# A change to a kernel

A Trainium2 kernel in Tile. Each change is traced through the code before it is run; then its result is given, and at the end why.

## The inputs

From the reference program:

~~~python
D_MODEL = 1024
BATCH = 1
SEQ = 1024
DEPTH = 1
DEC_BATCH = 1
DEC_SEQ = 64
PAST_LEN = 1024
CHUNK = 64
Q_BLOCK = 128
HG_KEY_DIM = 128
N_HG_HEADS = D_MODEL // HG_KEY_DIM
HG_VAL_DIM = D_MODEL // N_HG_HEADS
DA_HEAD_DIM = 64
N_DA_HEADS = D_MODEL // (2 * DA_HEAD_DIM)
DA_V_DIM = 2 * DA_HEAD_DIM
D_FF = 128 * ((8 * D_MODEL // 3 + 127) // 128)
CONV_WIDTH = 3
LN_EPS = 1e-5
DEEPNORM_ALPHA = (2 * DEPTH) ** 0.25
DEEPNORM_BETA = (8 * DEPTH) ** -0.25
DA_SCALE = DA_HEAD_DIM ** -0.5
HG_QK = N_HG_HEADS * HG_KEY_DIM
HG_V = N_HG_HEADS * HG_VAL_DIM
DA_QK = N_DA_HEADS * 2 * DA_HEAD_DIM
DA_V = N_DA_HEADS * DA_V_DIM
IN_SPLITS = (HG_QK, HG_QK, HG_V, HG_V, DA_QK, DA_QK, DA_V, D_MODEL, D_MODEL)
IN_WIDTH = sum(IN_SPLITS)
kernel_name = "hgrn2_diffattn_streaming_encoder_step"
~~~

The reference program's inputs, by name, type and shape:

~~~text
x_prompt: float32 [1, 1024, 1024]
x_sample: float32 [1, 64, 1024]
cache_k: float32 [1, 1, 1024, 8, 128]
cache_v: float32 [1, 1, 1024, 8, 128]
state_hgrn: float32 [1, 1, 8, 128, 128]
state_ffn_conv: float32 [1, 1, 2, 5632]
w_in: float32 [1, 1024, 9216]
hg_lb_logits: float32 [2, 1024]
hg_norm_g: float32 [1, 128]
da_lambda_q1: float32 [1, 64]
da_lambda_k1: float32 [1, 64]
da_lambda_q2: float32 [1, 64]
da_lambda_k2: float32 [1, 64]
da_subln_g: float32 [1, 128]
w_br_hg: float32 [1, 1024, 1024]
w_br_da: float32 [1, 1024, 1024]
w_out: float32 [1, 1024, 1024]
ln1_g: float32 [1, 1024]
ln1_b: float32 [1, 1024]
w_up: float32 [1, 1024, 5632]
conv_w: float32 [1, 3, 5632]
conv_b: float32 [1, 5632]
w_down: float32 [1, 2816, 1024]
ln2_g: float32 [1, 1024]
ln2_b: float32 [1, 1024]
~~~

## The kernel

This version passes the check below. Parts that the changes do not touch are left out, as marked.

~~~python
from contextlib import ExitStack
import numpy as np
import concourse.bass as bass
import concourse.bacc as bacc
import concourse.tile as tile
from concourse import mybir
from concourse.bass_utils import run_bass_kernel_spmd
F32 = mybir.dt.float32
F32R = mybir.dt.float32r
I32 = mybir.dt.int32
AF = mybir.ActivationFunctionType
ALU = mybir.AluOpType
AX = mybir.AxisListType
PSUM = bass.MemoryType.PSUM
DRAM = bass.MemoryType.DRAM
TCK = {"schedule_with_timeline_sim": True}
P = 128
D = 1024
KT = D // P
TP = 1024
TS = 64
T = TP + TS
H = 8
DFF = 2816
NF = DFF // P
EPS = 1e-5
ALPHA = 2.0 ** 0.25
LAM_INIT = 0.2
SUBG = 1.0 - LAM_INIT
# ... lines 30 to 35 stand in the diff
def ceil_even(n):
    return n + (n & 1)
class K:
    def __init__(self, tc, a, o, dbg=None):
        self.tc, self.nc, self.a, self.o = tc, tc.nc, a, o
        self.dbg = dbg or {}
        self.uid = 0
    def nm(self, s):
        self.uid += 1
        return f"{s}_{self.uid}"
    def load_w(self, src, kt=KT):
        nc = self.nc
# ... lines 48 to 63 stand in the diff
        nc = self.nc
        ps = pool.tile([P, 512], F32, tag="mm", name=self.nm("mm"))
        n = len(xh)
        for k in range(n):
            hi, lo = w[k]
            ops = ((hi, xh[k]), (hi, xl[k]), (lo, xh[k]))
# ... lines 70 to 78 stand in the diff
        self.ident = cp.tile([P, P], F32, name="ident")
        nc.sync.dma_start(self.ident, a["c_ident"])
    def setup_params(self, cp, pp):
        nc, a = self.nc, self.a
        self.eps = cp.tile([P, 1], F32, name="eps")
        nc.gpsimd.memset(self.eps, EPS)
        self.scc = cp.tile([P, 1], F32, name="scc")
        nc.gpsimd.memset(self.scc, SC)
        self.mhalf = cp.tile([P, 1], F32, name="mhalf")
        nc.gpsimd.memset(self.mhalf, -0.5)
        self.ones_v = cp.tile([P, P], F32R, name="ones_v")
        self.ones_d = cp.tile([P, P], F32, name="ones_d")
        self.ones_1 = tmp = cp.tile([P, P], F32, name="ones_1")
# ... lines 92 to 94 left out
        self.par = cp.tile([P, 320], F32, name="par")
        with ExitStack() as es:
# ... lines 97 to 108 left out
            offs, groups, cur, off = [], [[]], 0, 0
# ... lines 110 to 129 left out
            par = self.par
# ... lines 131 to 149 left out
            for i in (1, 2):
# ... lines 151 to 156 left out
                s = sp.tile([P, 1], F32, name=f"ls{i}")
                nc.vector.tensor_reduce(s, pr, AX.X, ALU.add)
                nc.scalar.activation(s, s, AF.Exp)
                es_.append(s)
            d = sp.tile([P, 1], F32, name="lamd")
            nc.vector.tensor_tensor(d, es_[0], es_[1], ALU.subtract)
            self.nlam = cp.tile([P, 1], F32, name="nlam")
            nc.vector.tensor_scalar(self.nlam, d, LAM_INIT, -1.0, ALU.add, ALU.mult)
            nc.vector.tensor_scalar(self.nlam, self.nlam, 2.0 ** 100, -2.0 ** 100, ALU.min, ALU.max)
# ... lines 166 to 177 stand in the diff
              for ci, (c0, cw) in enumerate(CHUNKS)]
        self.x = [([xh[:, k, :] for k in range(KT)], [xl[:, k, :] for k in range(KT)]) for xh, xl in xs]
        w = None
        for i in range(9):
            n = P if i < 8 else TS
            src = a["x_prompt"][0, i * P:(i + 1) * P] if i < 8 else a["x_sample"][0]
            tag, nb = (("P", 2), ("kn", 1), ("st", 1), ("oT", 1), ("vn", 2), ("X", 2))[(0, 1, 2, 3, 0, 4, 4, 5, 5)[i]]
            xn = hp.tile([P, D], F32, tag=tag, name=f"xn{i}", bufs=nb)
            nc.sync.dma_start(xn[:n], src)
# ... lines 187 to 191 left out
            for (c0, cw), (xh, xl) in zip(CHUNKS, xs):
                b, e = max(i * P, c0), min(i * P + n, c0 + cw)
                if b < e:
                    src, sl = ps[:, :, b - i * P:e - i * P], slice(b - c0, e - c0)
# ... lines 196 to 200 left out
        for (c0, cw), (xh, xl) in zip(CHUNKS, self.x):
# ... lines 202 to 205 left out
    def to_natural(self, pp, src, dst, tag="x"):
# ... lines 207 to 215 left out
    def hgrn(self, h, mm, sc, xs, hp, w0=None):
# ... lines 217 to 219 left out
        V, S, G = nc.vector, nc.scalar, nc.gpsimd
# ... lines 221 to 223 left out
        def ev(dst, eng):
            def f(c0, cw, ps):
                (S.copy if eng == 0 else V.tensor_copy)(dst[:, c0:c0 + cw], ps)
# ... lines 227 to 247 left out
        def lvl(B):
            hb = B // 2
            n = 8 if B == P else T // B
            X = hp.tile([P, T], F32, tag="X", name=self.nm("X"), bufs=2)
# ... lines 252 to 256 left out
            Pt = hp.tile([P, T], F32, tag="P", name=self.nm("P"), bufs=2)
# ... lines 258 to 264 left out
            if B == 64:
                for ch in range(8):
                    sl = slice(ch * 64, ch * 64 + 64)
# ... lines 268 to 271 left out
                for i in range(2):
                    sl = slice(i * hb, (i + 1) * hb)
# ... lines 274 to 277 left out
            for ch in range(8):
                st = Pt[:, ch * P:ch * P + m]
# ... lines 280 to 296 left out
        for B in (P,) + LEVELS:
            lvl(B)
        X = hp.tile([P, T], F32, tag="X", name=self.nm("X"), bufs=2)
# ... lines 300 to 302 left out
        Qp = hp.tile([P, T], F32, tag="P", name=self.nm("Qp"), bufs=2)
        S.activation(Qp, X, AF.Exp)
        S.activation(X, X, AF.Exp, scale=-1.0)
        G.tensor_tensor(X, X, k, ALU.mult)
        V.tensor_tensor(Qp, Qp, q, ALU.mult)
        for g in range(2):
            ps = sc.tile([P, 4, P], F32, tag="sc", name=self.nm("bs"))
            for i in range(4):
                sl = slice((g * 4 + i) * P, (g * 4 + i + 1) * P)
# ... lines 312 to 321 left out
        kn = hp.tile([P, 9, P], F32, tag="kn", name=f"kn{h}", bufs=1)
# ... lines 323 to 325 left out
        Qb = hp.tile([P, T], F32, tag="P", name=self.nm("Qb"), bufs=2)
# ... lines 327 to 335 left out
        st = hp.tile([P, 10, P], F32, tag="st", name=f"st{h}", bufs=1)
# ... lines 337 to 345 left out
        last = None
        for g in range(3):
            ops = xs.tile([P, 512], F32, tag="x", name=self.nm("o"))
            n, m = (4, P) if g < 2 else (1, TS)
            for i in range(n):
                ch = g * 4 + i
                dst = ops[:, i * P:i * P + m]
                s0 = st[:, max(ch - 1, 0), :] if g < 2 else st[:, 8, :]
# ... lines 354 to 362 left out
        sq = hp.tile([P, T], F32, tag="X", name=f"sq{h}", bufs=2)
        S.activation(sq, oT, AF.Square)
        sh = hp.tile([P, T], F32R, tag="sh", name=f"sh{h}", bufs=1)
        sl_ = hp.tile([P, T], F32R, tag="sl", name=f"sl{h}", bufs=1)
        G.tensor_copy(sh, sq)
        G.tensor_tensor(sl_, sq, sh.bitcast(F32), ALU.subtract)
        for c0, cw in CHUNKS:
            ms = xs.tile([P, 512], F32, tag="x", name=self.nm("ms"))
# ... lines 371 to 373 left out
        S.activation(sq, sq, AF.Exp, scale=-0.5)
# ... lines 375 to 377 left out
    def gates(self, mm, gp, js):
        nc = self.nc
        for j in js:
            def ev(c0, cw, ps, j=j):
# ... lines 382 to 385 left out
    def rms_out(self, av, n, m, rsc, yT, c0, dp, xs):
        nc = self.nc
        V, S, G = nc.vector, nc.scalar, nc.gpsimd
# ... lines 389 to 399 left out
        ps = xs.tile([P, 512], F32, tag="x", name=self.nm("yt"))
# ... lines 401 to 403 left out
    def da_prep(self, h, mm, dp):
# ... lines 405 to 407 left out
        V, S, G = nc.vector, nc.scalar, nc.gpsimd
        def ev(dst, scale=None):
            def f(c0, cw, ps):
                if scale is None:
                    S.copy(dst[:, c0:c0 + cw], ps)
                else:
                    S.mul(dst[:, c0:c0 + cw], ps, scale)
            return f
        def st(name, shape=(P, T)):
            return dp.tile(list(shape), F32, tag="st", name=f"{name}{h}", bufs=3)
        kT = st("kT")
        self.proj(mm, self.wcols(w, 5120 + c), self.x, ev(kT))
        B = []
        for hf in range(2):
            b = dp.tile([P, 2, 512], F32R, tag="B", name=self.nm("B"), bufs=4)
            kl = dp.tile([P, 512], F32R, tag="KL", name=self.nm("KL"), bufs=1)
            sl = slice(hf * 512, hf * 512 + 512)
# ... lines 425 to 434 left out
        kn = st("kn", (P, 9, P))
# ... lines 436 to 440 left out
        A = [None] * 4
        for hf in (3, 2, 1, 0):
            t = dp.tile([P, 2, 2, 256], F32R, tag="A", name=self.nm("A"), bufs=5)
            sl = slice(hf * 256, hf * 256 + 256)
# ... lines 445 to 468 left out
            ps = mm.tile([P, 512], F32, tag="mm", name=self.nm("ckt"))
# ... lines 470 to 477 left out
    def da_attend(self, h, prep, sc, xs, avp, dp):
        nc, o = self.nc, self.o
        c = h * P
        V, S, G = nc.vector, nc.scalar, nc.gpsimd
        A, B, vn, cv, kd, qb = prep
        yT = self.yTp.tile([P, T], F32, tag="yT", name=f"yT{h}", bufs=1)
# ... lines 484 to 486 left out
        for i in range(7, -1, -1):
# ... lines 488 to 525 left out
            for g in range((i + 4) // 4):
# ... lines 527 to 531 left out
                S.copy(wT[:, g * 4:g * 4 + nb, :], ps[:, :nb * P].rearrange("p (n e) -> p n e", e=P))
            for kb in range(i + 1):
                with ExitStack() as es:
                    if self.last_av is not None:
                        es.enter_context(self.tc.issue_after(self.last_av.ins))
                    self.last_av = nc.tensor.matmul(av[:, i % n4, :], wT[:, kb, :], vn[:, kb, :],
                                                    start=(kb == 0), stop=(kb == i))
            if i == n4:
# ... lines 540 to 549 stand in the diff
        A, B, vn, cv, kd, qb = prep
        pss = [sc.tile([P, 1024], F32, tag="sc", name=self.nm("sd")) for _ in range(2)]
        regs = [pss[0][:, 0:512], pss[0][:, 512:1024], pss[1][:, 0:64]]
        for t, r in zip(kd, regs):
            for i, (x, y) in enumerate(((0, 0), (0, 1), (1, 0))):
                nc.tensor.matmul(r, qb[:, x, :], t[:, y, :], start=(i == 0), stop=(i == 2))
        s = dp.tile([P, 8], F32, tag="smd", name=self.nm("smd"), bufs=2)
# ... lines 557 to 561 left out
        S.activation(E, pss[0], AF.Exp, bias=s[:, 2:3], accum_out=s[:, 3:4])
# ... lines 563 to 573 left out
        ps = xs.tile([P, 512], F32, tag="x", name=self.nm("wtd"))
# ... lines 575 to 577 left out
        ps = xs.tile([P, 512], F32, tag="x", name=self.nm("wtd2"))
        nc.tensor.transpose(ps[:64, :64], E2[:64, :], self.ident[:64, :64])
        S.copy(wT[:64, 8, :], ps[:64, :64])
# ... lines 581 to 584 left out
        self.rms_out(av[:64, :P].rearrange("p (n e) -> p n e", n=1), 1, 64, self.scc[:64], yT, TP, dp, xs)
    def load_parts(self, scr, pool, tag):
        nc = self.nc
        hs, ls = [], []
        for k in range(KT):
# ... lines 590 to 629 stand in the diff
                nc.tensor.matmul(var[:n, i:i + 1], x[:, b:b + n], self.ones_d[:, 0:1], start=(j == 0),
                                 stop=(j == len(sums) - 1))
        rs = lp.tile([P, 2, 3], F32, tag="rs", name=self.nm("rs"), bufs=2)
        rb = pp.tile([P, 512], F32, tag="mm", name=self.nm("rb"))
        full = cw // P
        for n, i0, i1 in ((P, 0, full), (cw % P, full, len(blocks))):
            if i0 < i1:
                V.tensor_scalar(rs[:n, 0, i0:i1], var[:n, i0:i1], EPS, None, ALU.add)
# ... lines 638 to 656 stand in the diff
        top = ExitStack()
        with top:
            dr = top.enter_context(tc.tile_pool(name="scr", bufs=1, space=DRAM))
            def scratch(name, rows):
                if name in self.dbg:
                    return self.dbg[name]
                return dr.tile([rows, T], F32, name=name)
            self.s_x = scratch("s_x", D)
            self.s_yh = scratch("s_yh", D)
            self.s_yd = scratch("s_yd", D)
            self.s_g = scratch("s_g", 2 * D)
            self.s_a = scratch("s_a", D)
            self.s_r = scratch("s_r", D)
# ... lines 670 to 678 stand in the diff
                with ExitStack() as es:
                    hp = es.enter_context(tc.tile_pool(name="hg", bufs=1, side="right", reuse_waits="tile"))
                    mm = es.enter_context(tc.tile_pool(name="mm_h", bufs=3, space=PSUM))
                    with tc.tile_pool(name="xps", bufs=2, space=PSUM) as xps, \
                            tc.tile_pool(name="rps", bufs=1, space=PSUM) as rps:
                        w0 = self.load_x(xp, hp, xps)
                        self.setup_params(cp, rps)
                    sc = es.enter_context(tc.tile_pool(name="sc_h", bufs=3, space=PSUM, reuse_waits="tile"))
                    xs = es.enter_context(tc.tile_pool(name="x_h", bufs=2, space=PSUM, reuse_waits="tile"))
# ... lines 688 to 695 left out
                    for i in range(2):
                        t = hp.tile([P, 9, P], F32, name=f"att{i}")
                        G.memset(t, 0.0)
                        self.att.append(t)
                    for h in range(self.dbg.get("nh", H) if stop != 2 else 0):
                        self.hgrn(h, mm, sc, xs, hp, w0 if h == 0 else None)
            if stop < 2:
                return
            mm = top.enter_context(tc.tile_pool(name="mm_d", bufs=2, space=PSUM, reuse_waits="tile"))
            es, pes = ExitStack(), ExitStack()
# ... lines 706 to 714 stand in the diff
                    self.gates(mm, gp, range(g, g + GATES[h]))
                    g += GATES[h]
                if h == 0:
                    self.store_x(gp)
                prep = self.da_prep(h, mm, dp)
                self.da_attend(h, prep, sc, xs, avp, dp)
            if stop >= 3:
                self.gates(mm, gp, range(g, 16))
# ... lines 723 to 733 stand in the diff
            if stop >= 5:
                self.ffn()
            else:
                self.hx.close()
    def br_hg(self, mm, gp):
        nc, a = self.nc, self.a
        V, S = nc.vector, nc.scalar
        CW = CHUNKS[0][1]
# ... lines 742 to 749 stand in the diff
                    hi = ys[ci % 2].tile([P, CW], F32R, tag=f"h{k}", name=self.nm("yhh"))
                    lo = ys[ci % 2].tile([P, CW], F32R, tag=f"l{k}", name=self.nm("yhl"))
                    raw = lo[:, :cw].bitcast(F32)
                    nc.sync.dma_start(raw, self.s_yh[k * P:(k + 1) * P, c0:c0 + cw])
                    S.copy(hi[:, :cw], raw)
                    V.tensor_tensor(lo[:, :cw], raw, hi[:, :cw].bitcast(F32), ALU.subtract)
                    hs.append(hi)
                    ls.append(lo)
                for j in range(KT):
                    if j % 4 == 0:
                        g = yp.tile([P, 4, CW], F32, tag="gb", name=self.nm("gb"), bufs=2)
                        src = self.s_g[j * P:(j + 4) * P, c0:c0 + cw].rearrange("(j p) t -> p j t", p=P)
                        nc.sync.dma_start(g[:, :, :cw], src)
                        S.activation(g[:, :, :cw], g[:, :, :cw], AF.Sigmoid)
                    ps = self.proj_chunk(mm, self.load_w(self.wcols(a["w_br_hg"][0], j * P)), hs, ls, cw)
# ... lines 765 to 897 stand in the diff
        ft = dx.enter_context(tc.tile_pool(name="ft", bufs=1, side="right", reuse_waits="tile"))
        for i, name in ((0, "conv_prompt"), (2, "conv_sample")):
            ps = lnp.tile([P, 512], F32, tag="mm", name=self.nm("cst"))
            nc.tensor.transpose(ps[:88, :P], cst[:, i:i + 2, :].rearrange("p r j -> p (r j)"), self.ident)
            t = ft.tile([P, P], F32, tag="cso", name=self.nm("cso"), bufs=2)
            V.tensor_copy(t[:88], ps[:88, :P])
            nc.sync.dma_start(o[name][0, 0].rearrange("r (j p) -> (r j) p", p=P), t[:88])
        gb = ft.tile([P, 2, D], F32, name="gb2")
        for i, name in enumerate(("ln2_g", "ln2_b")):
# ... lines 907 to 925 stand in the diff
            for j in range(KT):
                ps = mm.tile([P, 512], F32, tag="mm", name=self.nm("mm"))
                for g0, gn in ((0, 8), (8, 8), (16, 6)):
                    src = wd[g0 * P:(g0 + gn) * P, j * P:(j + 1) * P].rearrange("(k p) c -> p k c", p=P)
                    w = self.load_w(src, gn)
                    for k in range(gn):
                        f = g0 + k
                        hi, lo = w[k]
                        for i, (l, r) in enumerate(((hi, ah), (hi, al), (lo, ah))):
# ... lines 935 to 940 left out
                ps = lnp.tile([P, 3, P], F32, tag="mm", name=self.nm("yt"))
# ... lines 942 to 945 left out
            for i, (r, n) in enumerate(rows):
# ... lines 947 to 949 left out
                sq = ft.tile([P, D], F32, tag="sq", name=self.nm("sq"), bufs=1)
                S.activation(sq[:n], y, AF.Square, bias=m[:, 9:10], accum_out=m[:, 10:11])
                G.tensor_scalar(m[:, 10:11], m[:, 10:11], 1.0 / D, EPS, ALU.mult, ALU.add)
                G.tensor_tensor(m[:, 11:12], m[:, 10:11], self.mhalf[:n], ALU.pow)
                yo = ft.tile([P, D], F32, tag="yo", name=self.nm("yo"), bufs=2)[:n]
                V.scalar_tensor_tensor(yo, y, m[:, 9:10], gb[:n, 0], ALU.add, ALU.mult)
                V.scalar_tensor_tensor(yo, yo, m[:, 11:12], gb[:n, 1], ALU.mult, ALU.add)
                t0 = c0 + r
                k = min(n, TP - t0)
                nc.sync.dma_start(o["y_prompt"][0, t0:t0 + k], yo[:k])
# ... lines 960 to 967 stand in the diff
_OUTS = [("y_prompt", (1, TP, D)), ("y_sample", (1, TS, D)), ("k_prompt", (1, 1, TP, H, P)),
         ("v_prompt", (1, 1, TP, H, P)), ("hgrn_prompt", (1, 1, H, P, P)), ("conv_prompt", (1, 1, 2, 2 * DFF)),
         ("k_sample", (1, 1, TS, H, P)), ("v_sample", (1, 1, TS, H, P)), ("hgrn_sample", (1, 1, H, P, P)),
         ("conv_sample", (1, 1, 2, 2 * DFF))]
def constants():
    s = np.arange(P)[:, None]
    lv = []
    for B in LEVELS[1:]:
        col = np.arange(64)[None, :] // (B // 2)
# ... lines 977 to 991 left out
~~~

## The check

Each version is built for the chip and then run in the instruction-level simulator with its race detector on. The run must end, and the outputs must be finite and agree with the reference within bounds. A version can fail by a data race, a semaphore race, a deadlock, NaN or inf, wrong values, a read of memory that it has not written, or a refusal by the build. The simulator fills memory that was never written with NaN and refuses most reads of bytes that still belong to an earlier tile. Tile gives a tile its slot at its first write; tiles of one tag take their slots in the order in which the code first writes them, while other ready work may be reordered; a deadlock over slots is found when the kernel is built.

## Change 1, to the kernel above

~~~diff
--- before.py
+++ after.py
@@ -30,6 +30,10 @@
 NEG = -1e30
 SC = 2.0 ** -32
 CHUNKS = ((0, 364), (364, 362), (726, 362))
+QW = T // 4
+QUARTERS = tuple((i * QW, QW) for i in range(4))
+PRODUCTS = (("1", "a11", "b11"), ("5", "s1", "t1"), ("6", "s2", "t2"), ("2", "a12", "b21"), ("7", "s3", "t3"),
+            ("3", "s4", "b22"), ("4", "a22", "t4"))
 LEVELS = (64, 32, 16)
 BASE = 8
 GATES = (3, 1, 1, 2, 2, 2, 2, 2)
@@ -48,16 +52,99 @@
         out = []
         for k0 in range(0, kt, 4):
             kn = min(4, kt - k0)
-            wp, wb = self.wps[self.wi % len(self.wps)]
-            self.wi += 1
-            raw = wp.tile([P, 4, P], F32, tag="wraw", name=self.nm("wraw"), bufs=wb)
+            raw = self.wtile("wraw", F32)
             nc.sync.dma_start(raw[:, :kn, :], src[:, k0:k0 + kn, :])
-            hi = wp.tile([P, 4, P], F32R, tag="whi", name=self.nm("whi"), bufs=wb)
-            lo = wp.tile([P, 4, P], F32R, tag="wlo", name=self.nm("wlo"), bufs=wb)
-            nc.scalar.copy(hi[:, :kn, :], raw[:, :kn, :])
-            nc.vector.tensor_tensor(lo[:, :kn, :], raw[:, :kn, :], hi[:, :kn, :].bitcast(F32), ALU.subtract)
-            out += [(hi[:, k, :], lo[:, k, :]) for k in range(kn)]
+            out += self.split_w(raw, kn)
         return out
+    def wtile(self, tag, dt):
+        pools = self.wps[tag]
+        i = self.wi[tag] = self.wi.get(tag, -1) + 1
+        wp, wb = pools[i % len(pools)]
+        return wp.tile([P, 4, P], dt, tag=tag, name=self.nm(tag), bufs=wb)
+    def split_w(self, raw, kn=4):
+        nc = self.nc
+        hi, lo = self.wtile("whi", F32R), self.wtile("wlo", F32R)
+        nc.scalar.copy(hi[:, :kn, :], raw[:, :kn, :])
+        nc.vector.tensor_tensor(lo[:, :kn, :], raw[:, :kn, :], hi[:, :kn, :].bitcast(F32), ALU.subtract)
+        return [(hi[:, k, :], lo[:, k, :]) for k in range(kn)]
+    def seven_weights(self, w, c1, c2):
+        nc = self.nc
+        G = nc.gpsimd
+        raw = {}
+        for n, k0, c in (("a11", 0, c1), ("a21", 0, c2), ("a22", 4, c2), ("a12", 4, c1)):
+            raw[n] = self.wtile("wraw", F32)
+            nc.sync.dma_start(raw[n], w[k0 * P:(k0 + 4) * P, c:c + P].rearrange("(k p) c -> p k c", p=P))
+        out = {"a11": self.split_w(raw["a11"])}
+        s1 = self.wtile("wsum", F32)
+        G.tensor_tensor(s1, raw["a21"], raw["a22"], ALU.add)
+        out["s1"] = self.split_w(s1)
+        s2 = self.wtile("wsum", F32)
+        G.tensor_tensor(s2, s1, raw["a11"], ALU.subtract)
+        out["s2"] = self.split_w(s2)
+        out["a12"] = self.split_w(raw["a12"])
+        s3 = self.wtile("wsum", F32)
+        G.tensor_tensor(s3, raw["a11"], raw["a21"], ALU.subtract)
+        out["s3"] = self.split_w(s3)
+        s4 = self.wtile("wsum", F32)
+        G.tensor_tensor(s4, raw["a12"], s2, ALU.subtract)
+        out["s4"] = self.split_w(s4)
+        out["a22"] = self.split_w(raw["a22"])
+        return out
+    def seven_tokens(self, za, zb, tile):
+        nc = self.nc
+        V, S, G = nc.vector, nc.scalar, nc.gpsimd
+        (b11, b21), (b12, b22) = za, zb
+        out = {}
+        def split(n, z, eng=V):
+            hi, lo = tile(n + "h"), tile(n + "l")
+            S.copy(hi, z)
+            eng.tensor_tensor(lo, z, hi.bitcast(F32), ALU.subtract)
+            out[n] = [(hi[:, k, :], lo[:, k, :]) for k in range(4)]
+        split("b11", b11)
+        t1 = b11
+        G.tensor_tensor(t1, b12, b11, ALU.subtract)
+        split("t1", t1)
+        split("b22", b22)
+        t3 = b12
+        G.tensor_tensor(t3, b22, b12, ALU.subtract)
+        t2 = b22
+        G.tensor_tensor(t2, b22, t1, ALU.subtract)
+        split("t2", t2)
+        split("b21", b21)
+        split("t3", t3)
+        t4 = b21
+        G.tensor_tensor(t4, b21, t2, ALU.subtract)
+        split("t4", t4)
+        return out
+    def seven_products(self, lanes, tmp):
+        nc = self.nc
+        V, S = nc.vector, nc.scalar
+        st = [{} for _ in lanes]
+        for n, wn, xn in PRODUCTS:
+            for (w, x, put), d in zip(lanes, st):
+                bank = {"1": "A", "2": "A", "5": "C", "3": "C"}.get(n, "B")
+                first = bank not in d
+                if first:
+                    d[bank] = self.mm.tile([P, 512], F32, tag="mm", name=self.nm("mm"))
+                ps = d[bank][:, :QW]
+                for k in range(4):
+                    (hi, lo), (xh, xl) = w[wn][k], x[xn][k]
+                    for i, (l, r) in enumerate(((hi, xh), (hi, xl), (lo, xh))):
+                        nc.tensor.matmul(ps, l, r, start=(first and k == 0 and i == 0), stop=(k == 3 and i == 2),
+                                         skip_group_check=not first)
+                if n in "156":
+                    t = d[n] = tmp.tile([P, QW], F32, tag=f"p{n}", name=self.nm("p" + n), bufs=2)
+                    if n == "1":
+                        S.copy(t, ps)
+                    else:
+                        V.tensor_tensor(t, ps, d["1"], ALU.add)
+                    continue
+                row, half, other = {"2": (0, 0, None), "7": (1, 1, "5"), "3": (0, 1, "6"), "4": (1, 0, "1")}[n]
+                for sl, dst in put(row, half):
+                    if other is None:
+                        S.copy(dst, ps[:, sl])
+                    else:
+                        V.tensor_tensor(dst, ps[:, sl], d[other][:, sl], ALU.add)
     def wcols(self, w, c0):
         return w[:, c0:c0 + P].rearrange("(k p) c -> p k c", p=P)
     def proj_chunk(self, pool, w, xh, xl, cw):
@@ -70,9 +157,9 @@
             for i, (l, r) in enumerate(ops):
                 nc.tensor.matmul(ps[:, :cw], l, r[:, :cw], start=(k == 0 and i == 0), stop=(k == n - 1 and i == 2))
         return ps[:, :cw]
-    def proj(self, pool, wsrc, x, evac, w=None):
+    def proj(self, pool, wsrc, x, evac, w=None, chunks=CHUNKS):
         w = w or self.load_w(wsrc)
-        for (c0, cw), (xh, xl) in zip(CHUNKS, x):
+        for (c0, cw), (xh, xl) in zip(chunks, x):
             evac(c0, cw, self.proj_chunk(pool, w, xh, xl, cw))
     def setup(self, cp):
         nc, a = self.nc, self.a
@@ -166,12 +253,6 @@
             self.dcf = cp.tile([P, 1], F32, name="dcf")
             nc.gpsimd.memset(self.dcf, 1.0)
             nc.vector.tensor_copy(self.dcf[64:128, :], self.nlam[64:128, :])
-        self.qbd = []
-        for i in range(2):
-            t = cp.tile([P, 2, P], F32R, name=f"qbd{i}")
-            nc.vector.tensor_scalar(t.rearrange("p a b -> p (a b)")[:, 0:P], tmp, 0.0, None, ALU.mult)
-            nc.vector.tensor_scalar(t.rearrange("p a b -> p (a b)")[:, P:2 * P], tmp, 0.0, None, ALU.mult)
-            self.qbd.append(t)
     def load_x(self, xps, hp, sc):
         nc, a = self.nc, self.a
         xs = [[xps[ci].tile([P, KT, cw], F32R, name=f"x{ci}{i}") for i in range(2)]
@@ -540,10 +621,7 @@
                 self.decode(h, prep, sc, xs, avp, dp, yT)
             if i % n4 == 0:
                 self.rms_out(av, n4, P, rsc, yT, i * P, dp, xs)
-        if h == H - 1:
-            self.yT7 = yT
-        else:
-            nc.sync.dma_start(self.s_yd[c:c + P, :], yT)
+        nc.sync.dma_start(self.s_yd[c:c + P, :], yT)
     def decode(self, h, prep, sc, xs, avp, dp, yT):
         nc = self.nc
         V, S, G = nc.vector, nc.scalar, nc.gpsimd
@@ -590,40 +668,40 @@
             hi = pool.tile([P, T], F32R, name=f"{tag}h{k}")
             lo = pool.tile([P, T], F32R, name=f"{tag}l{k}")
             raw = lo.bitcast(F32)
-            if k == KT - 1:
-                raw = self.yT7
-            else:
-                nc.sync.dma_start(raw, scr[k * P:(k + 1) * P, :])
+            nc.sync.dma_start(raw, scr[k * P:(k + 1) * P, :])
             nc.scalar.copy(hi, raw)
             nc.vector.tensor_tensor(lo, raw, hi.bitcast(F32), ALU.subtract)
             hs.append(hi)
             ls.append(lo)
-        return [([t[:, c0:c0 + cw] for t in hs], [t[:, c0:c0 + cw] for t in ls]) for c0, cw in CHUNKS]
-    def layer_norm(self, z, cw, og, ob, pp, lp, wd, last=False, done=None):
+        return [([t[:, c0:c0 + cw] for t in hs], [t[:, c0:c0 + cw] for t in ls]) for c0, cw in QUARTERS]
+    def layer_norm(self, z, cw, og, ob, pp, lp, last=False):
         nc = self.nc
         V, S, G = nc.vector, nc.scalar, nc.gpsimd
-        acc = lp.tile([P, wd], F32, tag="acc", name=self.nm("acc"), bufs=3)
-        na = KT - 1 if last else KT
-        V.tensor_tensor(acc[:, :cw], z[:, 0, :cw], z[:, 1, :cw], ALU.add)
-        for j in range(2, na):
-            V.tensor_tensor(acc[:, :cw], acc[:, :cw], z[:, j, :cw], ALU.add)
+        def lt(tag, bufs):
+            return lp.tile([P, cw], F32, tag=tag, name=self.nm(tag), bufs=bufs)
         mean = pp.tile([P, 512], F32, tag="mm", name=self.nm("mean"))
-        nc.tensor.matmul(mean[:, :cw], self.ones_d, acc[:, :cw], start=True, stop=not last)
         if last:
-            nc.tensor.matmul(mean[:, :cw], self.ones_d, z[:, KT - 1, :cw], start=False, stop=True)
+            for j in range(KT):
+                nc.tensor.matmul(mean[:, :cw], self.ones_d, z[j], start=(j == 0), stop=(j == KT - 1))
+        else:
+            acc = lt("acc", 2)
+            V.tensor_tensor(acc, z[0], z[1], ALU.add)
+            for j in range(2, KT):
+                V.tensor_tensor(acc, acc, z[j], ALU.add)
+            nc.tensor.matmul(mean[:, :cw], self.ones_d, acc, start=True, stop=True)
         blocks = [(b, min(P, cw - b)) for b in range(0, cw, P)]
         var = pp.tile([P, 512], F32, tag="mm", name=self.nm("var"))
         sums = [None, None]
         for j in range(KT):
-            V.tensor_tensor(z[:, j, :cw], z[:, j, :cw], mean[:, :cw], ALU.subtract)
+            V.tensor_tensor(z[j], z[j], mean[:, :cw], ALU.subtract)
             i = j % 2 if last else 0
             if sums[i] is None:
-                sums[i] = lp.tile([P, wd], F32, tag="acc", name=self.nm("acc"), bufs=3)
-                S.activation(sums[i][:, :cw], z[:, j, :cw], AF.Square)
+                sums[i] = lt("acc", 2)
+                S.activation(sums[i], z[j], AF.Square)
                 continue
-            sq = lp.tile([P, wd], F32, tag="sq", name=self.nm("sq"), bufs=4)
-            S.activation(sq[:, :cw], z[:, j, :cw], AF.Square)
-            (V if i else G).tensor_tensor(sums[i][:, :cw], sums[i][:, :cw], sq[:, :cw], ALU.add)
+            sq = lt("sq", 3)
+            S.activation(sq, z[j], AF.Square)
+            (V if i else G).tensor_tensor(sums[i], sums[i], sq, ALU.add)
         sums = [x for x in sums if x is not None]
         for i, (b, n) in enumerate(blocks):
             for j, x in enumerate(sums):
@@ -638,19 +716,13 @@
                 G.tensor_tensor(rs[:n, 1, i0:i1], rs[:n, 0, i0:i1], self.mhalf[:n].to_broadcast([n, i1 - i0]),
                                 ALU.pow)
         for i, (b, n) in enumerate(blocks):
-            dg = lp.tile([P, P], F32, tag="dg", name=self.nm("dg"), bufs=3)
+            dg = lp.tile([P, P], F32, tag="dg", name=self.nm("dg"), bufs=2)
             V.tensor_scalar(dg[:n, :n], self.ident[:n, :n], rs[:n, 1, i:i + 1], None, ALU.mult)
             nc.tensor.matmul(rb[:, b:b + n], self.ones_1[:n, :], dg[:n, :n], start=True, stop=True)
         for j in range(KT):
             g, b = self.par[:, og + j:og + j + 1], self.par[:, ob + j:ob + j + 1]
-            if last:
-                V.scalar_tensor_tensor(z[:, j, :cw], z[:, j, :cw], g, rb[:, :cw], ALU.mult, ALU.mult)
-                S.activation(z[:, j, :cw], z[:, j, :cw], AF.Identity, bias=b)
-            else:
-                V.tensor_tensor(z[:, j, :cw], z[:, j, :cw], rb[:, :cw], ALU.mult)
-                S.activation(z[:, j, :cw], z[:, j, :cw], AF.Identity, bias=b, scale=g)
-            if done is not None:
-                done(j)
+            V.scalar_tensor_tensor(z[j], z[j], g, rb[:, :cw], ALU.mult, ALU.mult)
+            S.activation(z[j], z[j], AF.Identity, bias=b)
     def run(self, stop=99):
         tc, nc, a, o = self.tc, self.nc, self.a, self.o
         V, S, G = nc.vector, nc.scalar, nc.gpsimd
@@ -670,9 +742,11 @@
             self.s_act = scratch("s_act", DFF)
             cp = top.enter_context(tc.tile_pool(name="const", bufs=1))
             self.setup(cp)
-            self.wi = 0
-            self.wps = [(top.enter_context(tc.tile_pool(name="w", bufs=1)), 3)]
-            gp = top.enter_context(tc.tile_pool(name="gp", bufs=2))
+            self.wi = {}
+            w1 = (top.enter_context(tc.tile_pool(name="w", bufs=1)), 3)
+            self.wps = {k: [w1] for k in ("wraw", "whi", "wlo")}
+            gx = ExitStack()
+            gp = gx.enter_context(tc.tile_pool(name="gp", bufs=2))
             ex = ExitStack()
             xp = [ex.enter_context(tc.tile_pool(name=f"xT{i}", bufs=1)) for i in range(len(CHUNKS))]
             if True:
@@ -706,9 +780,15 @@
             sc = pes.enter_context(tc.tile_pool(name="sc_d", bufs=2, space=PSUM, reuse_waits="tile"))
             xs = pes.enter_context(tc.tile_pool(name="x_d", bufs=1, space=PSUM, reuse_waits="tile"))
             avp = pes.enter_context(tc.tile_pool(name="av_d", bufs=1, space=PSUM, reuse_waits="tile"))
-            self.yTp = top.enter_context(tc.tile_pool(name="yT", bufs=1, side="right", reuse_waits="tile"))
+            self.yTp = es.enter_context(tc.tile_pool(name="yT", bufs=1, side="right", reuse_waits="tile"))
             dp = es.enter_context(tc.tile_pool(name="da", bufs=1, side="right", reuse_waits="tile"))
             self.last_av = None
+            self.qbd = []
+            for i in range(2):
+                t = dp.tile([P, 2, P], F32R, name=f"qbd{i}")
+                for j in range(2):
+                    V.tensor_scalar(t[:, j, :], self.ones_1, 0.0, None, ALU.mult)
+                self.qbd.append(t)
             g = 0
             for h in range(self.dbg.get("nh", H)):
                 if stop >= 3:
@@ -723,11 +803,14 @@
             ex.close()
             if stop >= 4:
                 self.br_hg(mm, gp)
+            gx.close()
             es.close()
             pes.close()
             if stop < 4:
                 return
-            self.wps.append((top.enter_context(tc.tile_pool(name="w2", bufs=1, side="right", reuse_waits="tile")), 3))
+            w2 = top.enter_context(tc.tile_pool(name="w2", bufs=1, side="right", reuse_waits="tile"))
+            w2s, w2l = (w2, 3), (w2, 2)
+            self.wps = {"wraw": [w1, w2s], "wsum": [w2s], "whi": [w1, w2l, w1, w2l, w1], "wlo": [w1, w2l, w1, w2l, w1]}
             self.lnp = mm
             self.mm = top.enter_context(tc.tile_pool(name="mm_m", bufs=6, space=PSUM, reuse_waits="tile"))
             self.mix()
@@ -742,8 +825,9 @@
         with ExitStack() as es:
             ys = [es.enter_context(self.tc.tile_pool(name=f"yh{i}", bufs=1, reuse_waits="tile")) for i in range(2)]
             yp = es.enter_context(self.tc.tile_pool(name="gb", bufs=2, reuse_waits="tile"))
-            w = self.wps[0]
-            self.wps = [w, w, w, (es.enter_context(self.tc.tile_pool(name="w1", bufs=1, reuse_waits="tile")), 1)]
+            own, w = self.wps, self.wps["wraw"]
+            more = w * 3 + [(es.enter_context(self.tc.tile_pool(name="w1", bufs=1, reuse_waits="tile")), 1)]
+            self.wps = {k: more for k in own}
             for ci, (c0, cw) in enumerate(CHUNKS):
                 hs, ls = [], []
                 for k in range(KT):
@@ -765,133 +849,137 @@
                     t = gp.tile([P, CW], F32, tag="gt", name=self.nm("t"), bufs=3)
                     V.tensor_tensor(t[:, :cw], ps, g[:, j % 4, :cw], ALU.mult)
                     nc.sync.dma_start(self.s_a[j * P:(j + 1) * P, c0:c0 + cw], t[:, :cw])
-        self.wps = self.wps[:1]
+        self.wps = own
     def mix(self):
         tc, nc, a, o = self.tc, self.nc, self.a, self.o
         V, S, G = nc.vector, nc.scalar, nc.gpsimd
         mm, lnp = self.mm, self.lnp
-        self.hx = ExitStack()
-        ms = ExitStack()
-        lp = ms.enter_context(tc.tile_pool(name="lp", bufs=2, side="right", reuse_waits="tile"))
-        CW = CHUNKS[0][1]
+        self.hx, self.ux, self.a0x = ExitStack(), ExitStack(), ExitStack()
+        right = dict(side="right", reuse_waits="tile")
+        ms, ydx = ExitStack(), ExitStack()
+        lp = ms.enter_context(tc.tile_pool(name="lp", bufs=2, **right))
+        ydp = ydx.enter_context(tc.tile_pool(name="yd", bufs=1, **right))
         def small(tag):
-            return lp.tile([P, CW], F32, tag=tag, name=self.nm(tag), bufs=2)
-        ydx = ExitStack()
-        ydp = ydx.enter_context(tc.tile_pool(name="yd", bufs=1, side="right", reuse_waits="tile"))
+            return lp.tile([P, QW], F32, tag=tag, name=self.nm(tag), bufs=2)
         yd = self.load_parts(self.s_yd, ydp, "yd")
-        mp = self.hx.enter_context(tc.tile_pool(name="m", bufs=1, reuse_waits="tile"))
-        self.mp = mp
-        def part(name, late=False):
-            return mp.tile([P, KT, CW], F32R, tag="mu" if late else "mc", name=name, bufs=2 if late else 4)
-        mh, ml = zip(*[(part(f"mh{c}", c == 2), part(f"ml{c}", c == 2)) for c in range(len(CHUNKS))])
+        m1 = self.hx.enter_context(tc.tile_pool(name="m", bufs=1, reuse_waits="tile"))
+        def m1t(name, dt=F32R):
+            return m1.tile([P, 4, QW], dt, tag="mc", name=self.nm(name), bufs=16)
+        mh = [[m1t(f"mh{q}"), m1t(f"mh{q}")] for q in range(4)]
+        ml = [[m1t(f"ml{q}"), m1t(f"ml{q}")] for q in range(4)]
         for j in range(KT):
             def ev(c0, cw, ps, j=j):
-                ci = [c[0] for c in CHUNKS].index(c0)
+                q = c0 // QW
                 g, b, t = small("g"), small("b"), small("t")
-                nc.sync.dma_start(g[:, :cw], self.s_g[(8 + j) * P:(9 + j) * P, c0:c0 + cw])
-                S.activation(g[:, :cw], g[:, :cw], AF.Sigmoid)
-                nc.sync.dma_start(b[:, :cw], self.s_a[j * P:(j + 1) * P, c0:c0 + cw])
-                V.tensor_tensor(t[:, :cw], ps, g[:, :cw], ALU.mult)
-                V.tensor_tensor(t[:, :cw], t[:, :cw], b[:, :cw], ALU.add)
-                h = mh[ci][:, j, :cw]
-                S.copy(h, t[:, :cw])
-                V.tensor_tensor(ml[ci][:, j, :cw], t[:, :cw], h.bitcast(F32), ALU.subtract)
-            self.proj(mm, self.wcols(a["w_br_da"][0], j * P), yd, ev)
+                nc.sync.dma_start(g, self.s_g[(8 + j) * P:(9 + j) * P, c0:c0 + cw])
+                S.activation(g, g, AF.Sigmoid)
+                nc.sync.dma_start(b, self.s_a[j * P:(j + 1) * P, c0:c0 + cw])
+                V.tensor_tensor(t, ps, g, ALU.mult)
+                V.tensor_tensor(t, t, b, ALU.add)
+                h = mh[q][j // 4][:, j % 4, :]
+                S.copy(h, t)
+                V.tensor_tensor(ml[q][j // 4][:, j % 4, :], t, h.bitcast(F32), ALU.subtract)
+            self.proj(mm, self.wcols(a["w_br_da"][0], j * P), yd, ev, chunks=QUARTERS)
         ydx.close()
-        h0p = self.hx.enter_context(tc.tile_pool(name="h0", bufs=1, reuse_waits="tile"))
-        zx = ExitStack()
-        zp = zx.enter_context(tc.tile_pool(name="zp", bufs=1, side="right", reuse_waits="tile"))
-        self.hh, self.hl = [], []
-        for ci, (c0, cw) in enumerate(CHUNKS):
-            z = zp.tile([P, KT, CW], F32, tag="z", name=self.nm("z"), bufs=2)
+        ms.close()
+        m2 = self.hx.enter_context(tc.tile_pool(name="m2", bufs=1, reuse_waits="tile"))
+        def m2t(name, dt=F32R):
+            return m2.tile([P, 4, QW], dt, tag="mc", name=self.nm(name), bufs=14)
+        self.a0p = self.a0x.enter_context(tc.tile_pool(name="act0", bufs=1, **right))
+        self.up = self.ux.enter_context(tc.tile_pool(name="up", bufs=1, **right))
+        lx = ExitStack()
+        lp = lx.enter_context(tc.tile_pool(name="ln", bufs=2, **right))
+        self.xop = []
+        for qs in ((0, 2), (1, 3)):
+            zs = [[m2t(f"z{q}", F32), m2t(f"z{q}", F32)] for q in qs]
             for j in range(KT):
                 w = self.load_w(self.wcols(a["w_out"][0], j * P))
-                ps = self.proj_chunk(mm, w, [mh[ci][:, k, :] for k in range(KT)],
-                                     [ml[ci][:, k, :] for k in range(KT)], cw)
-                xr = small("g")
-                nc.sync.dma_start(xr[:, :cw], self.s_x[j * P:(j + 1) * P, c0:c0 + cw])
-                V.scalar_tensor_tensor(z[:, j, :cw], xr[:, :cw], ALPHA, ps, ALU.mult, ALU.add)
-            if ci == 0:
-                hh = h0p.tile([P, KT, CW], F32R, name="hh0")
-                hl = h0p.tile([P, KT, CW], F32R, name="hl0")
-            else:
-                hh, hl = part(f"hh{ci}"), part(f"hl{ci}")
-            def done(j):
-                if ci == 2 and j % 4:
-                    S.copy(hh[:, j, :cw], z[:, j, :cw])
-                else:
-                    G.tensor_copy(hh[:, j, :cw], z[:, j, :cw])
-                V.tensor_tensor(hl[:, j, :cw], z[:, j, :cw], hh[:, j, :cw].bitcast(F32), ALU.subtract)
-            self.layer_norm(z, cw, self.o_l1g, self.o_l1b, lnp, zp, CW, ci == 2, done)
-            nc.sync.dma_start(self.s_r.rearrange("(k p) t -> p k t", p=P)[:, :, c0:c0 + cw], z[:, :, :cw])
-            self.hh.append([hh[:, k, :] for k in range(KT)])
-            self.hl.append([hl[:, k, :] for k in range(KT)])
-        zx.close()
-        ms.close()
+                for q, z in zip(qs, zs):
+                    c0 = q * QW
+                    ps = self.proj_chunk(mm, w, [mh[q][k // 4][:, k % 4, :] for k in range(KT)],
+                                         [ml[q][k // 4][:, k % 4, :] for k in range(KT)], QW)
+                    xr = small("g")
+                    nc.sync.dma_start(xr, self.s_x[j * P:(j + 1) * P, c0:c0 + QW])
+                    V.scalar_tensor_tensor(z[j // 4][:, j % 4, :], xr, ALPHA, ps, ALU.mult, ALU.add)
+            for q, z in zip(qs, zs):
+                c0 = q * QW
+                self.layer_norm([z[k // 4][:, k % 4, :] for k in range(KT)], QW, self.o_l1g, self.o_l1b, lnp, lp,
+                                qs[0] == 1)
+                for i in range(2):
+                    nc.sync.dma_start(self.s_r.rearrange("(i k p) t -> i p k t", i=2, p=P)[i, :, :, c0:c0 + QW], z[i])
+            n = [0]
+            def optile(name, first=(qs[0] == 0)):
+                n[0] += 1
+                return (m1t if n[0] <= 8 else m2t)(name)
+            self.xop.append(self.seven_tokens(zs[0], zs[1], optile))
+        lx.close()
     def ffn(self):
         tc, nc, a, o = self.tc, self.nc, self.a, self.o
         V, S, G = nc.vector, nc.scalar, nc.gpsimd
         par = self.par
-        fx = ExitStack()
-        C0 = 256
         DCH = ((0, 256), (256, 288), (544, 288), (832, 256))
-        DW = 288
+        C0, DW = 256, 288
+        KEEP = NF - 2
         mm, lnp = self.mm, self.lnp
-        a0x = ExitStack()
-        a0p = a0x.enter_context(tc.tile_pool(name="act0", bufs=1, side="right", reuse_waits="tile"))
-        cst = a0p.tile([P, 4, 44], F32, name="cst")
-        a0h = [a0p.tile([P, C0], F32R, name=f"a0h{f}") for f in range(NF)]
-        a0l = [a0p.tile([P, C0], F32R, name=f"a0l{f}") for f in range(NF)]
-        ux = ExitStack()
-        up = ux.enter_context(tc.tile_pool(name="up", bufs=1, side="right", reuse_waits="tile"))
+        cst = self.a0p.tile([P, 4, 44], F32, name="cst")
+        a0h = {f: self.a0p.tile([P, C0], F32R, name=f"a0h{f}") for f in range(KEEP, NF)}
+        a0l = {f: self.a0p.tile([P, C0], F32R, name=f"a0l{f}") for f in range(KEEP, NF)}
+        up = self.up
+        cp = self.ux.enter_context(tc.tile_pool(name="upc", bufs=1, side="right", reuse_waits="tile"))
         W = T + 4
-        us, cs, ws = {}, {}, {}
-        def up_proj(f, which, ci):
-            j = f + which * NF
-            if f not in us:
-                us[f] = self.mp.tile([P, 2, W], F32, tag="mu", name=self.nm("u"), bufs=2)
-            u = us[f][:, which, :]
-            if ci == 0:
-                G.memset(u[:, 0:2], 0.0)
+        def new_u(f):
+            u = up.tile([P, 2, W], F32, tag="u", name=self.nm("u"), bufs=2)
+            for i in range(2):
+                j = f + i * NF
+                G.memset(u[:, i, 0:2], 0.0)
                 for r in range(2):
-                    G.tensor_copy(u[:, TP + 2 + r:TP + 3 + r],
+                    G.tensor_copy(u[:, i, TP + 2 + r:TP + 3 + r],
                                   par[:, self.o_st + r * 44 + j:self.o_st + r * 44 + j + 1])
-                ws[j] = self.load_w(self.wcols(a["w_up"][0], j * P))
-            c0, cw = CHUNKS[ci]
-            ps = self.proj_chunk(mm, ws[j], self.hh[ci], self.hl[ci], cw)
-            for s0, s1, off in ((0, TP, 2), (TP, T, 4)):
-                b, e = max(s0, c0), min(s1, c0 + cw)
-                if b < e:
-                    S.copy(u[:, b + off:e + off], ps[:, b - c0:e - c0])
-            if ci < 2:
-                return
-            G.tensor_copy(cst[:, 0:2, j], u[:, TP:TP + 2])
-            G.tensor_copy(cst[:, 2:4, j], u[:, W - 2:W])
-            c = up.tile([P, W], F32, tag="c", name=self.nm("c"), bufs=3)
-            S.activation(c[:, :W - 2], u[:, :W - 2], AF.Identity, bias=par[:, self.o_cb + j:self.o_cb + j + 1],
-                         scale=par[:, self.o_w0 + j:self.o_w0 + j + 1])
-            V.scalar_tensor_tensor(c[:, :W - 2], u[:, 1:W - 1], par[:, self.o_w1 + j:self.o_w1 + j + 1],
-                                   c[:, :W - 2], ALU.mult, ALU.add)
-            V.scalar_tensor_tensor(c[:, :W - 2], u[:, 2:W], par[:, self.o_w2 + j:self.o_w2 + j + 1],
-                                   c[:, :W - 2], ALU.mult, ALU.add)
-            cs[j] = c
-        def act(f):
-            val, gate = cs[f], cs[f + NF]
+            return u
+        def put(u, c):
+            def f(row, half):
+                t0 = (2 * half + c) * QW
+                for s0, s1, off in ((0, TP, 2), (TP, T, 4)):
+                    b, e = max(s0, t0), min(s1, t0 + QW)
+                    if b < e:
+                        yield slice(b - t0, e - t0), u[:, row, b + off:e + off]
+            return f
+        def weights(f):
+            return self.seven_weights(a["w_up"][0], f * P, (f + NF) * P)
+        def conv(f, u):
+            c = []
+            for i in range(2):
+                j = f + i * NF
+                G.tensor_copy(cst[:, 0:2, j], u[:, i, TP:TP + 2])
+                G.tensor_copy(cst[:, 2:4, j], u[:, i, W - 2:W])
+                t = cp.tile([P, W], F32, tag="c", name=self.nm("c"), bufs=2)
+                S.activation(t[:, :W - 2], u[:, i, :W - 2], AF.Identity,
+                             bias=par[:, self.o_cb + j:self.o_cb + j + 1],
+                             scale=par[:, self.o_w0 + j:self.o_w0 + j + 1])
+                V.scalar_tensor_tensor(t[:, :W - 2], u[:, i, 1:W - 1], par[:, self.o_w1 + j:self.o_w1 + j + 1],
+                                       t[:, :W - 2], ALU.mult, ALU.add)
+                V.scalar_tensor_tensor(t[:, :W - 2], u[:, i, 2:W], par[:, self.o_w2 + j:self.o_w2 + j + 1],
+                                       t[:, :W - 2], ALU.mult, ALU.add)
+                c.append(t)
+            val, gate = c
             S.activation(gate[:, :W - 2], gate[:, :W - 2], AF.Silu)
             V.tensor_tensor(val[:, :W - 2], val[:, :W - 2], gate[:, :W - 2], ALU.mult)
-            S.copy(a0h[f], val[:, :C0])
-            V.tensor_tensor(a0l[f], val[:, :C0], a0h[f].bitcast(F32), ALU.subtract)
+            if f >= KEEP:
+                S.copy(a0h[f], val[:, :C0])
+                V.tensor_tensor(a0l[f], val[:, :C0], a0h[f].bitcast(F32), ALU.subtract)
             row = slice(f * P, (f + 1) * P)
-            nc.sync.dma_start(self.s_act[row, C0:TP], val[:, C0:TP])
+            nc.sync.dma_start(self.s_act[row, 0:TP], val[:, 0:TP])
             nc.sync.dma_start(self.s_act[row, TP:T], val[:, TP + 2:W - 2])
-        order = [(0, 0, 0), (0, 0, 1), (0, 1, 0), (0, 1, 1), (1, 0, 0), (1, 0, 1), (0, 0, 2), (0, 1, 2), (1, 0, 2)]
-        order += [(1, 1, ci) for ci in range(3)]
-        order += [(f, which, ci) for f in range(2, NF) for which in range(2) for ci in range(3)]
-        for f, which, ci in order:
-            up_proj(f, which, ci)
-            if which == 1 and ci == 2:
-                act(f)
-        ux.close()
+        us = [new_u(f) for f in range(2)]
+        for c in range(2):
+            self.seven_products([(weights(f), self.xop[c], put(us[f], c)) for f in range(2)], up)
+        for f in range(2):
+            conv(f, us[f])
+        for f in range(2, NF):
+            u, w = new_u(f), weights(f)
+            self.seven_products([(w, self.xop[c], put(u, c)) for c in range(2)], up)
+            conv(f, u)
+        self.ux.close()
         self.hx.close()
         dx = ExitStack()
         ap = dx.enter_context(tc.tile_pool(name="act", bufs=1, reuse_waits="tile"))
@@ -907,19 +995,19 @@
             nc.sync.dma_start(gb[:, i], a[name].partition_broadcast(P))
         wd = a["w_down"][0]
         for ci, (c0, cw) in enumerate(DCH):
-            if ci == 0:
-                ah, al = a0h, a0l
-            else:
-                ah, al = [], []
-                for f in range(NF):
+            ah, al = [], []
+            for f in range(NF):
+                if ci == 0 and f >= KEEP:
+                    hi, lo = a0h[f], a0l[f]
+                else:
                     raw = ft.tile([P, DW], F32, tag="araw", name=self.nm("araw"), bufs=3)
                     nc.sync.dma_start(raw[:, :cw], self.s_act[f * P:(f + 1) * P, c0:c0 + cw])
                     hi = ap.tile([P, DW], F32R, tag="ah", name=self.nm("ah"), bufs=NF + 8)
                     lo = ap.tile([P, DW], F32R, tag="al", name=self.nm("al"), bufs=NF + 8)
                     S.copy(hi[:, :cw], raw[:, :cw])
                     V.tensor_tensor(lo[:, :cw], raw[:, :cw], hi[:, :cw].bitcast(F32), ALU.subtract)
-                    ah.append(hi)
-                    al.append(lo)
+                ah.append(hi)
+                al.append(lo)
             rows = [(r, min(P, cw - r)) for r in range(0, cw, P)]
             zn = [ft.tile([P, D], F32, tag="zn", name=self.nm("zn"), bufs=4) for _ in rows]
             sm = ft.tile([P, 3, 12], F32, tag="sm", name=self.nm("sm"), bufs=2)
@@ -960,8 +1048,7 @@
                 if k < n:
                     nc.sync.dma_start(o["y_sample"][0], yo[k:])
         dx.close()
-        a0x.close()
-        fx.close()
+        self.a0x.close()
 _INS = ["x_prompt", "x_sample", "cache_k", "cache_v", "state_hgrn", "state_ffn_conv", "w_in", "hg_lb_logits",
         "hg_norm_g", "da_lambda_q1", "da_lambda_k1", "da_lambda_q2", "da_lambda_k2", "da_subln_g", "w_br_hg",
         "w_br_da", "w_out", "ln1_g", "ln1_b", "w_up", "conv_w", "conv_b", "w_down", "ln2_g", "ln2_b"]
~~~

### Trace

1. Hunks in order.
- Constants: `QW` = 1088 // 4 = 272, `QUARTERS`, `PRODUCTS`.
- `load_w` goes through `wtile`/`split_w`; new `seven_weights` (tags wraw, wsum, whi, wlo), `seven_tokens`, `seven_products` (PSUM tag mm, SBUF tags p1, p5, p6, bufs 2).
- `proj` gains `chunks`.
- `qbd` moves from `cp` to `dp`.
- Head 7 now stores `yT` to `s_yd`; `load_parts` reads all 8 row blocks, sliced by quarters.
- `layer_norm` takes a list z; acc bufs 2, sq 3, dg 2.
- `run`: `wps` per tag, `gp` closed earlier, pool w2.
- `mix`: pools m (mc, 16), m2 (mc, 14), act0, up, ln; `lp` is rebound.
- `ffn`: tag u, tag c (bufs 2), `KEEP` = 20, `s_act` written from column 0.

2. Do the seven products give the right blocks? A row n of the weight block is an output group: a11, a12 belong to c1, a21, a22 to c2. With P1 = a11·b11, P5 = s1·t1, P6 = s2·t2, P2 = a12·b21, P7 = s3·t3, P3 = s4·b22, P4' = a22·t4, where t4 = b21 − t2. Bank A holds P1, then P1+P2 = C11, put at (0,0). Bank C holds P5, d["5"] = P5+P1. Bank B holds P6, d["6"] = P6+P1. After "7", B = P6+P7, plus d["5"] gives P1+P5+P6+P7 = C22 at (1,1). After "3", C = P5+P3, plus d["6"] gives C12 at (0,1). After "4", B = P6+P7+P4', plus d["1"] gives P1+P6+P7 − a22·(t2 − b21) = C21 at (1,0). All four match the Winograd form.

3. Token operands in place. `t1 = b11` ← b12 − b11 after `split("b11")` read it; `t3 = b12` ← b22 − b12 after t1 used b12; `t2 = b22` ← b22 − t1 after `split("b22")` and t3; `t4 = b21` ← b21 − t2 after `split("b21")`. Tile tracks each WAR pair, including the `s_r` store of z traced earlier. `t0 = (2 * half + c) * QW` gives quarters c and c+2, equal to `qs`.

4. PSUM accumulation. One tile per bank, 272 fp32 of 512 columns; `start=(first and k == 0 and i == 0)` clears once. The Trainium skill, "PSUM — Partial Sum Buffer", states that the last flag leaves the written-bits set and that a synchronised mid-group read is allowed. The later matmul into bank A waits for `S.copy(t, ps)` as a WAR. Two lanes × 3 banks = 6 = `mm_m` bufs; with `mm_d` 2 the total is 8 banks. Each `V.tensor_tensor` has one PSUM input.

5. Weight slots when `f >= 2`. wraw: w1 3 + w2 3 = 6, four needed. wsum 3: s4 needs s1's slot, whose readers (`split_w(s1)`, s2) come earlier. whi/wlo: 5 slots each, seven needed, in write order a11, s1, s2, a12, s3, s4, a22, which equals the product order 1,5,6,2,7,3,4. Within any seven consecutive picks of the cycle w1,w2,w1,w2,w1, the sixth reuses a slot of an earlier tile; it frees once both lanes ran that product. Those products need only earlier weights, six banks and two p tiles per tag. The chain advances.

6. Weight slots in the first block: `self.seven_products([(weights(f), self.xop[c], put(us[f], c)) for f in range(2)], up)`. Fourteen whi tiles are written: f0's seven, then f1's seven, tag order fixed per pool. f1's a11 is tile 8, so about three of f0's earlier tiles must be released first: f0 products 1, 5, 6 and more must run ahead of f1's product 1 despite trace order. Does anything chain lane 0 behind lane 1? Lane 0 "5" writes mm tile 3 (trace order A0, A1, C0, C1, B0, B1). First writes of a tag keep code order: C0 is first written after A1. A1's first write is f1's product 1, which needs whi tile 8.

7. Step 6 with slots. Let the cycle position of f0's a11 be r; tiles 1..8 take positions r..r+7. For r = 0: w1 gets tiles 1,3,5,6,8 and w2 gets 2,4,7. Tile 8 is w1's fifth with 3 slots: two of tiles 1, 3, 5 and 6 must be released. Tile 3 is s2, read by product 6 into B0; tiles 5 and 6 are s3 and s4, read by products 7 and 3 into B0 and C0; both banks are written after A1: a cycle. r = 1: w1 gets 2,4,5,7, w2 gets 1,3,6,8; tile 8 is w2's fourth with 2 slots, needing two of tiles 1, 3 and 6 released: same cycle. r = 2: w1 1,3,4,6,8: needs 1 and 3. r = 3: w2 1,4,6; w1 2,3,5,7,8: needs two of 2, 3, 5 and 7 (s1, s2, s3, a22; C0 and B0). r = 4: w1 1,2,4,6,7; w2 3,5,8: needs tile 3 or 5. Every r gives a slot cycle: A1 waits on whi tile 8, tile 8 waits on release of s2 or of another tile read into B0 or C0, and B0 and C0 follow A1. The actual value: `mix` issues 16 whi for `w_br_da` and 32 for `w_out`; earlier counts depend on left-out lines and do not matter.

8. Does the tag-order rule for whi bind tile 8 as counted? Within one pool and tag the writes follow code order, and `weights(0)` is fully traced before `weights(1)` in the list comprehension, so the counts in step 7 hold. This deadlock over slots is found at build.

9. An earlier build error: `small` after `ms.close()`. The closure reads `lp` late, and `lp` is rebound to pool ln before `small("g")` in the `w_out` loop, so the tile comes from the open pool.

10. mc slots. m1: 16 mh/ml tiles fill it. In pass (0,2) the 8 optiles from m1 take the slots of quarters 0 and 2 (8 tiles), released after their matmuls. `seven_tokens` makes 7 × 2 = 14 tiles: 8 from m1, 6 from m2. m2: z 4 + 6 in pass one, z 4 + 6 in pass two = 20 against 14; the first four z are released after their splits, leaving 6 + 4 + 6 = 16 at peak unless pass-two z free. Pass two's m2 tiles are t2l-onward: tiles 9..14 = b21h, b21l, t3h, t3l, t4h, t4l (tiles 1..8 are b11, t1, b22, t2 pairs). Free slots: 14 − 10 = 4 for b21 and t3 pairs; b11 (t1) frees after t2, b12 after split t3, giving two more for t4. It closes.

11. `layer_norm` with `last`: both acc slots hold `sums`, no `acc` is taken. Without it: acc plus one sum, 2 slots. Blocks 128, 128, 16 fit `rs` [P,2,3]. `mean` is released before `rb` needs its bank.

12. Remaining reads. `u` columns: 0:2 memset, 2..1026 and 1028..1092 from `put`, 1026..1028 from `par`. `s_act` is written over 0:T before the DCH loads. `s_yd` has all eight heads. `qbd` is zeroed from `ones_1`, whose fill lies in left-out lines. The SBUF total cannot be formed from the printed lines.

13. Weighing. The arithmetic and most slot counts hold. Step 7 shows a slot cycle between whi/wlo and the mm tag on every cycle offset in the two-weight-set call. A refusal for space or pool order is possible but not shown. The forecast is a deadlock found at build.

Verdict before the run: it deadlocks (chance of passing: 22 in 100).

### Result

The version deadlocked.

~~~text
DeadlockException: Deadlock detected!
Tile u_2583_17054 (needed by I-17055, InstMemset from kernel.py::934) is waiting for a slot of tag 'u' of pool 'up' (bufs=2); all of that tag's slots are held by u_2465_16440, u_2466_16447.
Tile whi_2493_16506 (needed by I-16508, InstTensorCopy from kernel.py::67) is waiting for a slot of tag 'whi' of pool 'w' (bufs=3); all of that tag's slots are held by whi_2477_16474, whi_2482_16484, whi_2485_16490.
Tile whi_2496_16512 (needed by I-16514, InstTensorCopy from kernel.py::67) is waiting for a slot of tag 'whi' of pool 'w2' (bufs=2); all of that tag's slots are held by whi_2474_16468, whi_2487_16494.
Tile wsum_2506_16532 (needed by I-16533, InstTensorTensor from kernel.py::89) is waiting for a slot of tag 'wsum' of pool 'w2' (bufs=3); all of that tag's slots are held by wsum_2495_16510, wsum_2498_16516, wsum_2503_16526.
Tile wraw_2546_16782 (needed by I-16783, InstDMACopy from kernel.py::76) is waiting for a slot of tag 'wraw' of pool 'w2' (bufs=3); all of that tag's slots are held by wraw_2492_16504, wraw_2524_16738, wraw_2526_16742.
Tile wraw_2525_16740 (needed by I-16741, InstDMACopy from kernel.py::76) is waiting for a slot of tag 'wraw' of pool 'w' (bufs=3); all of that tag's slots are held by wraw_2489_16498, wraw_2491_16502, wraw_2523_16736.
If the tiles on a line above must be live at the same time, raise bufs= for their tag or give some of them another tag.
  line 1075, in kernel: with tile.TileContext(nc, **TCK) as tc:
~~~

## Trying a fix

Steps 6 and 7 found this fault. `whi_2493` is the second set's a11; pool `w` is held by s2, s3 and s4 (2477, 2482, 2485), while `w2` holds s1 (2474) and a22. Each set needs its products traced before the next set, in both passes.

~~~diff
--- before.py
+++ after.py
@@ -973,5 +973,6 @@
         us = [new_u(f) for f in range(2)]
         for c in range(2):
-            self.seven_products([(weights(f), self.xop[c], put(us[f], c)) for f in range(2)], up)
+            for f in range(2):
+                self.seven_products([(weights(f), self.xop[c], put(us[f], c))], up)
         for f in range(2):
             conv(f, us[f])
~~~

With one lane per call, banks A, C and B are first written in the order of that set's own weights. Its sixth and seventh `whi` tiles wait only for products 1 and 5, so no wait reaches a later set. The order passes (0, 2) then (1, 3) and the seven products stay. Six banks and two tiles per p tag suffice. The remaining risk is a space refusal, race or numeric bound that the deadlock hid. Chance of passing: 80 in 100.

The patched version passed the check.

The run confirms that no slot cycle is left in either pass, and that no space refusal or second fault lay behind it; the patched version was not run on a chip. The patch cures the fault and gives up the interleaving of two weight sets in the first block. "Each set needs its products traced before the next set" is too strong: enough `whi` and `wlo` slots, or splitting each weight just before its product in both lanes, would also break this cycle. The second keeps raw weights and sums of both lanes live longer, so `wraw` and `wsum` would have to be counted again.

## Why change 1 failed

The deciding rule is Tile's: tiles of one tag are first written in code order, so lane 0's banks C and B cannot be written before lane 1's bank A. The message names no `mm` tile; that edge comes from the code.

Before the change, `order` loaded three weight sets ahead. They made six `whi` tiles for 3 + 3 slots, and all three sets had their last use before a fourth was loaded.

On a chip. The build stops while the instructions are being ordered, so no program exists and nothing reaches a chip.

The trace in hindsight. Steps 6 and 7 decided it, and the message shows step 7's case r = 0. Its cases r = 1, 3 and 4 hold as well.

It is false for r = 2: tile 8 then needs two of tiles 1, 3, 4, 6 released, and 1 and 4 suffice, because `a12` (tile 4) is read by product "2" into lane 0's bank A, which is already written. The message itself shows tile 4 released and tile 7 in its slot. So "Every r gives a slot cycle", step 13's "on every cycle offset" and step 6's "f0 products 1, 5, 6 and more must run ahead" claim too much. The forecast does not depend on this: the second pass starts 14 picks later, so r = 2 in the first pass would give r = 1 in the second, where the cycle holds. In step 10, "t2l-onward" should be "after t2l": t2l is tile 8, and the list starts at tile 9.

The pass of the patched version settles the doubt of steps 12 and 13 about space and pool order. Step 12's `ones_1` fill rested on left-out lines.

To carry over. When operands for several interleaved lanes are all prepared before a shared consumer loop, count them against their tag's slots in each pool. Then check whether the tile that frees a slot is read by work whose output tile is first written after the work that is waiting.
